# Rescheduling of the spatial-gating mix around the gate transposes and first attention scores, plus a transpose for the per-token scale

A Trainium2 kernel in raw Bass, reviewed for correctness before it was run.

## The reference

~~~python
import math
import jax, jax.numpy as jnp
from jax import lax
import numpy as np
D_MODEL = 1024
BATCH = 1
SEQ = 512
DEPTH = 2
MEM_LEN = 256
D_FF = 2816
D_CONV = 512
CONV_WIDTH = 31
D_SGU = 512
SGU_GROUPS = 4
SGU_CHUNK = 128
SGU_GROUP_DIM = D_SGU // SGU_GROUPS
NSA_HEADS = 8
NSA_KV_GROUPS = 2
NSA_HEADS_PER_GROUP = NSA_HEADS // NSA_KV_GROUPS
NSA_HEAD_DIM = 64
CMP_LEN = 32
CMP_STRIDE = 16
SEL_BLOCK = 64
TOP_N = 16
WINDOW = 512
Q_BLOCK = 128
X_HEADS = 4
X_HEAD_DIM = 128
N_BRANCHES = 3
NEG_INF = -1e30
FORCE_SCORE = 1e4
EPS = 1e-6
COLS_CONV = 2 * D_CONV
COLS_SGU = 2 * D_SGU
COLS_Q = NSA_HEADS * NSA_HEAD_DIM
COLS_KV = 3 * 2 * NSA_KV_GROUPS * NSA_HEAD_DIM
COLS_NSA_GATE = NSA_HEADS * 3
COLS_MERGE = N_BRANCHES * D_MODEL
IN_COLS = COLS_CONV + COLS_SGU + COLS_Q + COLS_KV + COLS_NSA_GATE + COLS_MERGE
SPLITS = [COLS_CONV,
          COLS_CONV + COLS_SGU,
          COLS_CONV + COLS_SGU + COLS_Q,
          COLS_CONV + COLS_SGU + COLS_Q + COLS_KV,
          COLS_CONV + COLS_SGU + COLS_Q + COLS_KV + COLS_NSA_GATE]
kernel_name = 'hybrid_conv_sgu_nsa_macaron_block'
def _rms_norm(x, g):
    xf = x.astype(jnp.float32)
    y = xf * lax.rsqrt(jnp.mean(xf * xf, axis=-1, keepdims=True) + EPS)
    return (y * g.astype(jnp.float32)).astype(x.dtype)
def _layer_norm(x, g, b):
    xf = x.astype(jnp.float32)
    mu = jnp.mean(xf, axis=-1, keepdims=True)
    var = jnp.mean(jnp.square(xf - mu), axis=-1, keepdims=True)
    y = (xf - mu) * lax.rsqrt(var + EPS)
    return (y * g.astype(jnp.float32) + b.astype(jnp.float32)).astype(x.dtype)
def _masked_softmax(s, mask):
    return jax.nn.softmax(jnp.where(mask, s, NEG_INF), axis=-1)
def _alibi_slopes(n):
    return jnp.asarray(2.0 ** (-8.0 * np.arange(1, n + 1) / n), dtype=jnp.float32)
def _swiglu(x, wi, wo):
    a, b = jnp.split(x @ wi, 2, axis=-1)
    return (jax.nn.silu(a) * b) @ wo
def _conv_module(z, w, bias, ln_g, ln_b):
    a, g = jnp.split(z, 2, axis=-1)
    h = a * jax.nn.sigmoid(g)
    h = lax.conv_general_dilated(h, w[:, None, :], window_strides=(1,),
                                 padding=[(CONV_WIDTH - 1, 0)],
                                 dimension_numbers=('NWC', 'WIO', 'NWC'),
                                 feature_group_count=D_CONV) + bias
    return jax.nn.silu(_layer_norm(h, ln_g, ln_b))
def _spatial_gating(z, norm_g, ws, b):
    B, T = z.shape[0], z.shape[1]
    u, v = jnp.split(jax.nn.gelu(z), 2, axis=-1)
    v = _rms_norm(v, norm_g).reshape(B, T // SGU_CHUNK, SGU_CHUNK, SGU_GROUPS, SGU_GROUP_DIM)
    mixed = jnp.einsum('gts,bcsgk->bctgk', jnp.tril(ws), v) + b.T[None, None, :, :, None]
    return u * mixed.reshape(B, T, D_SGU)
def _compress(x, idx, pe, w1, w2):
    B, G = x.shape[0], x.shape[2]
    blocks = x[:, idx] + pe[:, None, :]
    blocks = jnp.swapaxes(blocks, 2, 3).reshape(B, idx.shape[0], G, -1)
    return jax.nn.silu(blocks @ w1) @ w2
def _nsa(q, kv, gate_logits, q_g, k_g, cmp_pe, cmp_w1, cmp_w2):
    B, T = q.shape[0], q.shape[1]
    G, HG, dh = NSA_KV_GROUPS, NSA_HEADS_PER_GROUP, NSA_HEAD_DIM
    scale = 1.0 / math.sqrt(dh)
    slopes = _alibi_slopes(NSA_HEADS).reshape(G, HG)
    q = _rms_norm(q.reshape(B, T, G, HG, dh), q_g)
    kv = kv.reshape(B, T, 6, G, dh)
    k_cmp, v_cmp, k_sel, v_sel, k_win, v_win = (kv[:, :, i] for i in range(6))
    k_sel = _rms_norm(k_sel, k_g[1])
    k_win = _rms_norm(k_win, k_g[2])
    n_cmp = (T - CMP_LEN) // CMP_STRIDE + 1
    cmp_start = CMP_STRIDE * jnp.arange(n_cmp)
    cmp_idx = cmp_start[:, None] + jnp.arange(CMP_LEN)[None, :]
    cmp_end = cmp_start + CMP_LEN - 1
    kc = _rms_norm(_compress(k_cmp, cmp_idx, cmp_pe[0], cmp_w1[0], cmp_w2[0]), k_g[0])
    vc = _compress(v_cmp, cmp_idx, cmp_pe[1], cmp_w1[1], cmp_w2[1])
    n_sel = T // SEL_BLOCK
    n_top = min(TOP_N, n_sel)
    sel_start = SEL_BLOCK * jnp.arange(n_sel)
    overlap = ((cmp_start[:, None] < sel_start[None, :] + SEL_BLOCK)
               & (cmp_end[:, None] >= sel_start[None, :])).astype(jnp.float32)
    kb = k_sel.reshape(B, n_sel, SEL_BLOCK, G, dh).transpose(0, 3, 1, 2, 4)
    vb = v_sel.reshape(B, n_sel, SEL_BLOCK, G, dh).transpose(0, 3, 1, 2, 4)
    kp = jnp.pad(k_win, ((0, 0), (WINDOW, 0), (0, 0), (0, 0)))
    vp = jnp.pad(v_win, ((0, 0), (WINDOW, 0), (0, 0), (0, 0)))
    n_qb = T // Q_BLOCK
    qb = q.reshape(B, n_qb, Q_BLOCK, G, HG, dh).transpose(1, 0, 2, 3, 4, 5)
    gb = jax.nn.sigmoid(gate_logits).reshape(B, n_qb, Q_BLOCK, G, HG, 3).transpose(1, 0, 2, 3, 4, 5)
    gather = jax.vmap(jax.vmap(lambda blocks, ix: blocks[ix]))
    def block_fn(args):
        c, qc, gc = args
        t = c * Q_BLOCK + jnp.arange(Q_BLOCK)
        d_c = t[:, None] - cmp_end[None, :]
        m_c = d_c >= 0
        s_c = (jnp.einsum('bqghd,bngd->bghqn', qc, kc).astype(jnp.float32) * scale
               - slopes[:, :, None, None] * d_c.astype(jnp.float32))
        p_c = _masked_softmax(s_c, m_c) * m_c
        o_c = jnp.einsum('bghqn,bngd->bqghd', p_c.astype(vc.dtype), vc)
        imp = jnp.einsum('bghqn,nj->bgqj', p_c, overlap)
        cur = t // SEL_BLOCK
        j = jnp.arange(n_sel)
        forced = (j[None, :] == 0) | (j[None, :] == cur[:, None]) | (j[None, :] == cur[:, None] - 1)
        imp = jnp.where(sel_start[None, :] <= t[:, None], jnp.where(forced, FORCE_SCORE, imp), NEG_INF)
        top_val, top_idx = lax.top_k(imp, n_top)
        ks = gather(kb, top_idx)
        vs = gather(vb, top_idx)
        pos = top_idx[..., None] * SEL_BLOCK + jnp.arange(SEL_BLOCK)
        d_s = t[None, None, :, None, None] - pos
        m_s = (top_val > 0.5 * NEG_INF)[..., None] & (d_s >= 0)
        s_s = (jnp.einsum('bqghd,bgqnkd->bghqnk', qc, ks).astype(jnp.float32) * scale
               - slopes[:, :, None, None, None] * d_s[:, :, None].astype(jnp.float32))
        s_s = s_s.reshape(B, G, HG, Q_BLOCK, n_top * SEL_BLOCK)
        m_s = m_s.reshape(B, G, 1, Q_BLOCK, n_top * SEL_BLOCK)
        p_s = _masked_softmax(s_s, m_s)
        o_s = jnp.einsum('bghqm,bgqmd->bqghd', p_s.astype(vs.dtype),
                         vs.reshape(B, G, Q_BLOCK, n_top * SEL_BLOCK, dh))
        kw = lax.dynamic_slice_in_dim(kp, c * Q_BLOCK, Q_BLOCK + WINDOW, axis=1)
        vw = lax.dynamic_slice_in_dim(vp, c * Q_BLOCK, Q_BLOCK + WINDOW, axis=1)
        s_pos = c * Q_BLOCK - WINDOW + jnp.arange(Q_BLOCK + WINDOW)
        d_w = t[:, None] - s_pos[None, :]
        m_w = (d_w >= 0) & (d_w < WINDOW) & (s_pos[None, :] >= 0)
        s_w = (jnp.einsum('bqghd,bsgd->bghqs', qc, kw).astype(jnp.float32) * scale
               - slopes[:, :, None, None] * d_w.astype(jnp.float32))
        p_w = _masked_softmax(s_w, m_w)
        o_w = jnp.einsum('bghqs,bsgd->bqghd', p_w.astype(vw.dtype), vw)
        return gc[..., 0:1] * o_c + gc[..., 1:2] * o_s + gc[..., 2:3] * o_w
    out = lax.map(block_fn, (jnp.arange(n_qb), qb, gb))
    return out.transpose(1, 0, 2, 3, 4, 5).reshape(B, T, NSA_HEADS * dh)
def _memory_cross_attention(h, mem_n, wq, wkv, q_g, k_g, wo):
    B, T = h.shape[0], h.shape[1]
    M = mem_n.shape[1]
    q = _rms_norm((h @ wq).reshape(B, T, X_HEADS, X_HEAD_DIM), q_g)
    k, v = jnp.split(mem_n @ wkv, 2, axis=-1)
    k = _rms_norm(k.reshape(B, M, X_HEADS, X_HEAD_DIM), k_g)
    v = v.reshape(B, M, X_HEADS, X_HEAD_DIM)
    s = jnp.einsum('bthd,bmhd->bhtm', q, k).astype(jnp.float32) / math.sqrt(X_HEAD_DIM)
    p = jax.nn.softmax(s, axis=-1)
    o = jnp.einsum('bhtm,bmhd->bthd', p.astype(v.dtype), v)
    return o.reshape(B, T, X_HEADS * X_HEAD_DIM) @ wo
def setup_inputs(seed: int = 0) -> dict:
    key = jax.random.key(seed)
    ks = list(jax.random.split(key, 40))
    L = DEPTH
    dh = NSA_HEAD_DIM
    def nrm(shape, scale):
        return jax.random.normal(ks.pop(), shape, jnp.float32) * scale
    def gain(shape):
        return 1.0 + nrm(shape, 0.02)
    return {
        'x': nrm((BATCH, SEQ, D_MODEL), 1.0),
        'mem': nrm((BATCH, MEM_LEN, D_MODEL), 1.0),
        'norm_ffn1': gain((L, D_MODEL)),
        'ffn1_wi': nrm((L, D_MODEL, 2 * D_FF), D_MODEL ** -0.5),
        'ffn1_wo': nrm((L, D_FF, D_MODEL), D_FF ** -0.5),
        'norm_mix': gain((L, D_MODEL)),
        'w_in': nrm((L, D_MODEL, IN_COLS), D_MODEL ** -0.5),
        'conv_w': nrm((L, CONV_WIDTH, D_CONV), CONV_WIDTH ** -0.5),
        'conv_b': nrm((L, D_CONV), 0.02),
        'conv_ln_g': gain((L, D_CONV)),
        'conv_ln_b': nrm((L, D_CONV), 0.02),
        'conv_out': nrm((L, D_CONV, D_MODEL), D_CONV ** -0.5),
        'sgu_norm': gain((L, D_SGU)),
        'sgu_ws': nrm((L, SGU_GROUPS, SGU_CHUNK, SGU_CHUNK), SGU_CHUNK ** -0.5),
        'sgu_b': nrm((L, SGU_GROUPS, SGU_CHUNK), 0.02),
        'sgu_out': nrm((L, D_SGU, D_MODEL), D_SGU ** -0.5),
        'nsa_q_norm': gain((L, dh)),
        'nsa_k_norm': gain((L, 3, dh)),
        'cmp_pe': nrm((L, 2, CMP_LEN, dh), 0.1),
        'cmp_w1': nrm((L, 2, CMP_LEN * dh, dh), (CMP_LEN * dh) ** -0.5),
        'cmp_w2': nrm((L, 2, dh, dh), dh ** -0.5),
        'nsa_out': nrm((L, NSA_HEADS * dh, D_MODEL), (NSA_HEADS * dh) ** -0.5),
        'w_out': nrm((L, D_MODEL, D_MODEL), D_MODEL ** -0.5),
        'norm_xattn': gain((L, D_MODEL)),
        'mem_norm': gain((L, D_MODEL)),
        'xq': nrm((L, D_MODEL, X_HEADS * X_HEAD_DIM), D_MODEL ** -0.5),
        'xkv': nrm((L, D_MODEL, 2 * X_HEADS * X_HEAD_DIM), D_MODEL ** -0.5),
        'xq_norm': gain((L, X_HEAD_DIM)),
        'xk_norm': gain((L, X_HEAD_DIM)),
        'xo': nrm((L, X_HEADS * X_HEAD_DIM, D_MODEL), (X_HEADS * X_HEAD_DIM) ** -0.5),
        'norm_ffn2': gain((L, D_MODEL)),
        'ffn2_wi': nrm((L, D_MODEL, 2 * D_FF), D_MODEL ** -0.5),
        'ffn2_wo': nrm((L, D_FF, D_MODEL), D_FF ** -0.5),
    }
def reference(x, mem, norm_ffn1, ffn1_wi, ffn1_wo, norm_mix, w_in,
              conv_w, conv_b, conv_ln_g, conv_ln_b, conv_out,
              sgu_norm, sgu_ws, sgu_b, sgu_out,
              nsa_q_norm, nsa_k_norm, cmp_pe, cmp_w1, cmp_w2, nsa_out,
              w_out, norm_xattn, mem_norm, xq, xkv, xq_norm, xk_norm, xo,
              norm_ffn2, ffn2_wi, ffn2_wo):
    h = x
    for l in range(DEPTH):
        h = h + 0.5 * _swiglu(_rms_norm(h, norm_ffn1[l]), ffn1_wi[l], ffn1_wo[l])
        n = _rms_norm(h, norm_mix[l])
        z = n @ w_in[l]
        z_conv, z_sgu, z_q, z_kv, z_ngate, z_merge = jnp.split(z, SPLITS, axis=-1)
        y_a = _conv_module(z_conv, conv_w[l], conv_b[l], conv_ln_g[l], conv_ln_b[l]) @ conv_out[l]
        y_b = _spatial_gating(z_sgu, sgu_norm[l], sgu_ws[l], sgu_b[l]) @ sgu_out[l]
        y_c = _nsa(z_q, z_kv, z_ngate, nsa_q_norm[l], nsa_k_norm[l],
                   cmp_pe[l], cmp_w1[l], cmp_w2[l]) @ nsa_out[l]
        g_a, g_b, g_c = jnp.split(jax.nn.sigmoid(z_merge), N_BRANCHES, axis=-1)
        h = h + (g_a * y_a + g_b * y_b + g_c * y_c) @ w_out[l]
        h = h + _memory_cross_attention(_rms_norm(h, norm_xattn[l]), _rms_norm(mem, mem_norm[l]),
                                        xq[l], xkv[l], xq_norm[l], xk_norm[l], xo[l])
        h = h + 0.5 * _swiglu(_rms_norm(h, norm_ffn2[l]), ffn2_wi[l], ffn2_wo[l])
    return h
_drawn_inputs = setup_inputs
def setup_inputs(seed=0):
    import zlib
    import numpy as np
    out = dict(_drawn_inputs(seed))
    spreads = {}
    factors = {'norm_ffn1': 4.579,
     'norm_mix': 3.71,
     'conv_b': 3.375,
     'conv_ln_g': 5.616,
     'conv_ln_b': 6.84,
     'sgu_norm': 8.0,
     'sgu_b': 6.235,
     'nsa_q_norm': 8.0,
     'nsa_k_norm': 8.0,
     'norm_xattn': 8.0,
     'mem_norm': 8.0,
     'xq_norm': 8.0,
     'xk_norm': 8.0,
     'norm_ffn2': 5.43}
    for name, (base, spread) in spreads.items():
        noise = np.random.default_rng([zlib.crc32(name.encode()), seed]).standard_normal(out[name].shape)
        drawn = base * np.exp(spread * noise) if base else spread * noise
        out[name] = __import__('jax').numpy.asarray(drawn.astype(out[name].dtype))
    for name, factor in factors.items():
        out[name] = (out[name] * factor).astype(out[name].dtype)
    return out
~~~

## The kernel before

This version passed the check below.

Parts that the change does not touch are left out, as marked.

~~~python
from contextlib import ExitStack
import concourse.bass as bass
from concourse import mybir
F32 = mybir.dt.float32
F32R = mybir.dt.float32r
BF16 = mybir.dt.bfloat16
ALU = mybir.AluOpType
ACT = mybir.ActivationFunctionType
AX_X = mybir.AxisListType.X
P = 128
EPS = 1e-6
NEG = -1e30
def trunk(nc, x, mem, norm_ffn1, ffn1_wi, ffn1_wo, norm_mix, w_in, conv_w, conv_b, conv_ln_g,
          conv_ln_b, conv_out, sgu_norm, sgu_ws, sgu_b, sgu_out, nsa_q_norm, nsa_k_norm, cmp_pe,
          cmp_w1, cmp_w2, nsa_out, w_out, norm_xattn, mem_norm, xq, xkv, xq_norm, xk_norm, xo,
          norm_ffn2, ffn2_wi, ffn2_wo, out):
    _, T, D = x.shape
    L = norm_ffn1.shape[0]
    M = mem.shape[1]
    F = ffn1_wo.shape[1]
    CONV_W, DC = conv_w.shape[1:]
    GROUPS, CHUNK = sgu_b.shape[1:]
    DS = sgu_norm.shape[1]
    DH = nsa_q_norm.shape[1]
    XDH = xq_norm.shape[1]
    CMP_LEN = cmp_pe.shape[2]
    HEADS = nsa_out.shape[1] // DH
    KVG = 2
    CMP_STRIDE = CMP_LEN // 2
    NCMP = (T - CMP_LEN) // CMP_STRIDE + 1
    assert T == 512 and D == 1024 and DC == 512 and DS == 512 and CHUNK == P and GROUPS == 4
    assert DH == 64 and HEADS == 8 and XDH == P and M == 256 and F % P == 0 and NCMP == 31
    KD = D // P
    KB = DC // P
    TT = T // P
    FT = F // P
    C_SGU, C_Q = 2 * DC, 2 * DC + 2 * DS
    C_KV = C_Q + HEADS * DH
    C_NG = C_KV + 6 * KVG * DH
    C_MG = C_NG + 3 * HEADS
    PAIRS = HEADS // KVG
    NG = 3 * HEADS
    slope = [2.0 ** (-8.0 * (h + 1) / HEADS) for h in range(HEADS)]
    CH = [8, 8, FT - 16]
    FFN = 2 * FT + 3 * KD
    U_MIX = FFN
    U_CONV = U_MIX
    U_KV = U_CONV + 8
    U_Q0 = U_KV + 6
    U_SGU = U_Q0 + 1
    U_Q1 = U_SGU + 8
    U_NG = U_Q1 + 1
    U_QP2 = U_NG + 2
    U_G = U_QP2 + 2
    U_XKV = U_G + 48
    U_WO = U_XKV + 8
    U_XQ = U_WO + 8
    U_XO = U_XQ + 4
    U_F2 = U_XO + 4
    U = U_F2 + FFN
    assert U % 4 == 0
    ctx = ExitStack()
    with ctx:
        def sb(name, shape, dt=F32):
            return ctx.enter_context(nc.sbuf_tensor(name, shape, dt))
# ... lines 66 to 77 left out
        VW = DH + 1
# ... lines 79 to 121 left out
        NP_ROWS = 126
        NPAR = NP_ROWS + 4 * CONV_W
# ... lines 124 to 126 left out
        TP = T + CONV_W - 1
        cin = convb[:, 0:4 * TP].rearrange("p (j t) -> p j t", j=4)
        cacc = convb[:, 4 * TP:4 * TP + 4 * T].rearrange("p (j t) -> p j t", j=4)
        HL = CMP_LEN // 2
# ... lines 131 to 155 left out
        P_CB, P_LG, P_LB, P_SG = 40, 44, 48, 52
        P_XQ, P_XK, P_NQ, P_NK, P_PE, P_CW = 56, 57, 58, 59, 62, NP_ROWS
        def col(c, rows=slice(0, P)):
            return par[rows, c:c + 1]
        pg = ctx.enter_context(nc.psum_tensor("pg", [P, 4, T], F32))
        pA = ctx.enter_context(nc.psum_tensor("pA", [P, 4, T], F32))
        pS, pT, pO = pA[:, 0:2, :], pA[:, 2, :], pA[:, 3, :]
        NSTAT = 16
        COLS = (3, 0, 2, 1)
        NS = PAIRS * TT
        RING = 2
# ... lines 167 to 178 left out
        EXTRA = {3: "q2", 4: "mean", 6: "var", 10: "q3"}
        EXTRA_AT = {3: 4, 4: 4, 6: 5, 10: 3}
# ... lines 181 to 187 left out
        TURN_AT = {2: (0, 3), 3: (0, 3, 6), 4: (0, 3, 6, 11), 5: (0, 3, 6, 10, 12)}
        VALUE_AT = {2: {8: (0, 1)}, 3: {8: (0, 1), 11: (2,)}, 4: {8: (0, 1), 16: (2, 3)},
                    5: {8: (0, 1), 14: (2, 3), 17: (4,)}}
        STEP = {key: n for n, key in enumerate(order)}
        GRP = {key: n for n, key in enumerate(seq)}
        NSTEP, NGRP = len(STEP), len(GRP)
# ... lines 194 to 202 left out
        SLOT = {key: n for n, key in enumerate(slots)}
        NSC = len(SLOT)
# ... lines 205 to 214 left out
        XSTEP = {key: n for n, key in enumerate(
# ... lines 216 to 220 left out
        def sig(name, per_layer, lead=0):
            rises[name] = (per_layer, lead)
            return ctx.enter_context(nc.semaphore(name))
# ... lines 224 to 312 left out
        consts = ctx.enter_context(nc.semaphore("consts"))
        pro_ld = ctx.enter_context(nc.semaphore("pro_ld"))
        pro_par = ctx.enter_context(nc.semaphore("pro_par"))
        pro_tr = ctx.enter_context(nc.semaphore("pro_tr"))
        pro_cp = ctx.enter_context(nc.semaphore("pro_cp"))
        fin_tr = ctx.enter_context(nc.semaphore("fin_tr"))
        fin0_tr = sig("fin0_tr", 0)
        fin0_cp = sig("fin0_cp", 0)
        fin_act = ctx.enter_context(nc.semaphore("fin_act"))
        fin_dve = ctx.enter_context(nc.semaphore("fin_dve"))
        FIN = (fin_act, fin_act, fin_dve, fin_act)
        def fin_count(n):
            return FIN[:n + 1].count(FIN[n])
        stored = ctx.enter_context(nc.semaphore("stored"))
        pconst = ctx.enter_context(nc.semaphore("pconst"))
        block = ctx.enter_context(nc.Block())
        BR = {"B": 4, "A": 0, "C": 4}
        CT = 0
        BRANCH = (1, 0, 2)
# ... lines 332 to 473 left out
        def _(pool):
            pool.sem_inc(split_l, risen(split_l, 0, 0))
            pool.memset(ident[:, :], 0.0)
            pool.memset(ones[:, :], 1.0)
            pool.memset(bdon[:, :], 0.0)
            pool.memset(tri[:, :], 1.0)
# ... lines 480 to 484 left out
            pool.iota(tab[:, :], pattern=[[1, T]], base=-(T - P), channel_multiplier=-1,
                      allow_small_or_imprecise_dtypes=True)
            pool.iota(tabc[:, :, :], pattern=[[-P, 4], [CMP_STRIDE, NCMP]], base=CMP_LEN - 1,
                      channel_multiplier=-1, allow_small_or_imprecise_dtypes=True)
            pool.drain().then_inc(pconst, 1)
            pool.wait_ge(pconst, 1)
# ... lines 491 to 544 left out
        def _(pe):
            mm = pe.matmul
            def unit(l, u, i, kt, rh, rl, n=T, before=None, between=None):
                s = u % 4
# ... lines 549 to 551 left out
                for k in range(kt):
                    if before:
                        before(k)
                    mm(o, wH[:, s, k, :], rh(k), start=(k == 0), stop=False)
                    if between:
                        between()
                    mm(o, wH[:, s, k, :], rl(k), start=False, stop=False)
                    if between:
                        between()
                    last = mm(o, wL[:, s, k, :], rh(k), start=False, stop=(k == kt - 1))
                    if k == kt - 1:
                        last.then_inc(unit_mm, 1)
                    if between:
                        between()
            def by_token(l, u0, done, behind=()):
                for i in range(4):
                    u = u0 + i
                    pe.wait_ge(split_l, risen(split_l, l, u + 1))
                    for a in range(TT):
# ... lines 571 to 574 left out
                        for h in range(2):
                            k = 2 * i + h
                            high = wH[:, u % 4, 4 * h:4 * h + 4, :].rearrange("p a c -> p (a c)")
                            low = wL[:, u % 4, 4 * h:4 * h + 4, :].rearrange("p a c -> p (a c)")
                            mm(o, gxH[:, k, at], high, start=(k == 0), stop=False)
                            mm(o, gxL[:, k, at], high, start=False, stop=False)
                            last = mm(o, gxH[:, k, at], low, start=False, stop=(k == KD - 1))
                        if a == TT - 1:
                            last.then_inc(unit_mm, 1)
# ... lines 584 to 587 left out
            def stat(l, s, weights, n=T):
                pe.wait_ge(stat_in, risen(stat_in, l, s + 1 if s < 6 else s))
                mm(pO[:, 0:n], weights[:, :], sacc[:, 0:n], start=True, stop=True)\
                    .then_inc(stat_mm, 1)
            def within(n, piece):
# ... lines 593 to 603 left out
            def ffn(l, u, f, n_norm, s_norm):
                ft = 0
                for ch, n in enumerate(CH):
                    first = 0
                    if ch == 0:
                        for c in range(4):
                            unit(l, u + c, 0, KD, gH, gL,
                                 before=norm_ready(l, n_norm) if c == 0 else None,
                                 between=within(14, lambda: stat(l, s_norm, ones))
                                 if c == 1 and s_norm else None)
                            if c == 1 and s_norm == 0:
                                stat(l, s_norm, ones)
                        first = 1
                    with pe.Fori(first, n // 2) as i:
# ... lines 618 to 622 left out
                    for m in range(KD):
                        unit(l, u + m, 0, n, lambda k: hH[:, k, :], lambda k: hL[:, k, :],
                             before=hid if m == 0 else None)
                        if f == 1 and l == L - 1 and ch == len(CH) - 1 and m == 5:
                            pe.wait_ge(evac, risen(evac, l, u + 4))
                            for a in range(TT):
                                for k in range(4):
                                    last = turn(pA[:, a, k * P:(k + 1) * P],
                                                xT[:, k, a * P:(a + 1) * P])
                            last.then_inc(fin0_tr, 1)
                    u += KD
                    ft += n
            def turn(dst, src, k=P):
                return pe.transpose(dst, src, ident[0:k, 0:k])
            pe.sem_inc(unit_mm, risen(unit_mm, 0, 0))
            pe.wait_ge(consts, 1)
            pe.wait_ge(pro_ld, 16 * TT)
            for k in range(KD):
                if k >= 4:
                    pe.wait_ge(pro_cp, k - 4 + 1)
                for a in range(TT):
                    last = turn(pg[:, k % 4, a * P:(a + 1) * P], xnat[:, a, k * P:(k + 1) * P])
                last.then_inc(pro_tr, 1)
                if k == 4:
                    pe.wait_ge(pro_par, 16 * (11 + 8))
                    for l in range(L):
                        last = turn(pT[:, l * P:l * P + NP_ROWS], ctab[0:NP_ROWS, l, :], NP_ROWS)
                    last.then_inc(pro_tr, 1)
            for l in range(L):
                ffn(l, 0, 0, 0, 0)
                def v_rows(n):
                    pe.wait_ge(t_free, risen(t_free, l, n + 1))
                    pe.wait_ge(evac, risen(evac, l, U_KV + 4 + 2 * n))
                    for a in range(TT):
                        last = turn(pT[:, a * P:(a + 1) * P], tb[:, n, a * P:(a + 1) * P])
                    last.then_inc(v_tr, 1)
                pe.wait_ge(small, risen(small, l, 16 * 19))
                turn(pA[:, 0, 0:4 * CONV_W], cwt[0:4 * CONV_W, :], 4 * CONV_W).then_inc(cw_tr, 1)
                unit(l, U_CONV, 0, KD, gH, gL, before=norm_ready(l, 1))
                unit(l, U_CONV + 1, 0, KD, gH, gL)
                unit(l, U_CONV + 2, 0, KD, gH, gL, between=within(6, lambda: stat(l, 1, ones)))
                for g in range(GROUPS):
                    last = turn(pT[:, g * P:(g + 1) * P], wsn[:, g, :])
                last.then_inc(ws_tr, 1)
                for j in range(3, 8):
                    unit(l, U_CONV + j, 0, KD, gH, gL)
                pe.wait_ge(rs_ok, risen(rs_ok, l, 1))
                for a in range(TT):
                    last = mm(pO[:, a:a + 1], rstd[0:1, a * P:(a + 1) * P], ones[0:1, 0:1],
                              start=True, stop=True)
                last.then_inc(rs_mm, 1)
                for j in range(4):
                    unit(l, U_KV + j, 0, KD, gH, gL)
                unit(l, U_KV + 4, 0, KD, gH, gL, between=within(6, lambda: stat(l, 2, bdon)))
                v_rows(0)
                unit(l, U_KV + 5, 0, KD, gH, gL)
                stat(l, 3, bdon)
                def cmp_ready(k):
                    if k == KD - 1:
                        pe.wait_ge(blk_in, risen(blk_in, l, 1))
                        pe.wait_ge(t_free, risen(t_free, l, 2))
                        pe.wait_ge(stat_rt, risen(stat_rt, l, 4))
                unit(l, U_Q0, 0, KD, gH, gL, before=cmp_ready)
                for i in range(2):
                    for j in range(CMP_LEN):
                        for g in range(KVG):
                            r = slice(g * DH, (g + 1) * DH)
                            last = mm(pA[r, 2 + g, 32 * i:32 * i + NCMP],
                                      w1[i][j // HL][r, j % HL, :], blk[i][r, j, :],
                                      start=(j == 0), stop=(j == CMP_LEN - 1))
                last.then_inc(cmp1, 1)
                def compressed():
                    pe.wait_ge(cmp_act, risen(cmp_act, l, 1))
                    for g in range(KVG):
                        r = slice(g * DH, (g + 1) * DH)
                        mm(pA[r, 3, 0:NCMP], w2[r, 0, :], hc[r, 0, 0:NCMP], start=True, stop=True)
                    for g in range(KVG):
                        r = slice(g * DH, (g + 1) * DH)
                        last = mm(pA[0:NCMP, 3 - g, P:P + DH], hc[r, 1, 0:NCMP],
                                  w2[r, 1, :], start=True, stop=True)
                    last.then_inc(cmp2, 1)
                def key_norm():
                    stat(l, 4, bdon, NCMP)
                    v_rows(1)
                by_token(l, U_SGU, v_mm,
                         (compressed, key_norm, lambda: stat(l, 5, bdon)))
                for j in range(4, 8):
                    unit(l, U_SGU + j, 0, KD, gH, gL)
                unit(l, U_Q1, 0, KD, gH, gL)
# ... lines 712 to 715 left out
                def gates_turned():
                    pe.wait_ge(t_free, risen(t_free, l, 3))
                    pe.wait_ge(ng_sig, risen(ng_sig, l, 1))
                    for a in range(TT):
                        last = turn(pT[:, a * P:(a + 1) * P], hb[:, a * P:(a + 1) * P])
                    last.then_inc(ng_tr, 1)
                def mixed(c):
                    if c == 0:
                        pe.wait_ge(vn, risen(vn, l, 1))
# ... lines 725 to 727 left out
                    for g in range(GROUPS):
                        last = mm(pO[:, g * P:(g + 1) * P], vG[:, c, g * P:(g + 1) * P],
                                  wsT[:, g, :], start=True, stop=True)
                    last.then_inc(sg_mm, 1)
                def scores(key):
# ... lines 733 to 735 left out
                    if isinstance(key, str):
                        j = int(key[1:])
                        pe.wait_ge(q_ok, risen(q_ok, l, j + 1))
                        for c in range(TT):
                            for e in range(KVG):
                                h = slice(e * DH, (e + 1) * DH)
                                last = mm(pS[:, e, 32 * c:32 * c + NCMP],
                                          qT[h, j, c * P:(c + 1) * P], kcn[h, 0:NCMP],
                                          start=True, stop=True)
                    else:
                        s, b = key
                        j, c = pair_col(s)
                        n = (c + 1) * P
                        for e in range(KVG):
                            h = slice(e * DH, (e + 1) * DH)
                            last = mm(pS[:, e, 0:n], qT[h, j, c * P:(c + 1) * P], kT[h, b, 0:n],
                                      start=True, stop=True)
                    last.then_inc(s_mm, 1)
                def t_bank(key):
# ... lines 755 to 760 left out
                def turned(s, g):
# ... lines 762 to 768 left out
                    for x, (b, k) in enumerate(groups(s)[g]):
                        for e in range(KVG):
                            at = slice((2 * x + e) * P, (2 * x + e + 1) * P)
                            if b < 2:
                                last = turn(bank[:, at], probs(s)[:, b, e, k * P:(k + 1) * P])
                            else:
                                last = turn(bank[0:NCMP, at], pc[:, j % 2, e, c, 0:NCMP])
                    last.then_inc(st_mm, 1)
                def values(s, g):
                    j, c = pair_col(s)
                    n = GRP[s, g]
                    pe.wait_ge(st_out, risen(st_out, l, STEP[s, g] + 1))
                    if n == 0:
                        pe.wait_ge(sg_out, risen(sg_out, l, TT))
                    elif s % TT == 0 and g == 0:
                        if j == 1:
                            pe.wait_ge(o_st, risen(o_st, l, 1))
                        else:
                            pe.wait_ge(c_l, risen(c_l, l, j))
                    all_of_step = entries(s)
                    for x, (b, k) in enumerate(groups(s)[g]):
                        for e in range(KVG):
                            at = slice((2 * x + e) * P, (2 * x + e + 1) * P)
                            o = pO[e * DH:(e + 1) * DH, c * P:(c + 1) * P]
                            if b < 2:
                                v, p = vt[:, k, 2 * b + e, 0:DH], pt[:, n % RING, at]
                            else:
                                v, p = vcs[0:NCMP, e, 0:DH], pt[0:NCMP, n % RING, at]
                            last = mm(o, v, p, start=((b, k) == all_of_step[0]),
                                      stop=((b, k) == all_of_step[-1]))
                    last.then_inc(pv, 1)
                def middle(key, s):
                    bank = t_bank(key)
                    pe.wait_ge(stat_in, risen(stat_in, l, s))
                    weights = bdon if key in ("q2", "q3") else ones
                    mm(bank[:, :], weights[:, :], sacc[:, :], start=True, stop=True)\
                        .then_inc(st_mm, 1)
                def gate(n, between=None):
                    unit(l, gate_unit(n), 0, KD, gH, gL, between=between)
                def branch(n, between=None):
                    br = "BAC"[n // 8]
                    def ready(k):
                        if br == "C":
                            pe.wait_ge(c_l, risen(c_l, l, k + 1))
                        else:
                            pe.wait_ge(br_l, risen(br_l, l, (0 if br == "B" else 4) + k + 1))
                    unit(l, branch_unit_of(n), 0, KB, lambda k: hH[:, BR[br] + k, :],
                         lambda k: hL[:, BR[br] + k, :], before=ready if n % 8 == 0 else None,
                         between=between)
                def opening(p):
                    if p in (1, 5, 9, 11):
                        mixed((1, 5, 9, 11).index(p))
                    if p == 2:
                        scores("c0")
                    if p == 7:
                        gates_turned()
                    if p == 8:
                        scores((0, 0))
                    if p == 13:
                        scores((0, 1))
                def attention(i, p):
                    n = len(groups(i - 1))
                    if p in TURN_AT[n]:
                        turned(i - 1, TURN_AT[n].index(p))
                    elif i in EXTRA and p == 3 * EXTRA_AT[i]:
                        middle(EXTRA[i], {"q2": 8, "mean": 9, "var": 10, "q3": 11}[EXTRA[i]])
                    elif p in (1, 8):
                        if i < NS:
                            scores((i, p // 8))
                    elif p == 16:
                        if i % TT == TT - 1 and f"c{i // TT + 1}" in SLOT:
                            scores(f"c{i // TT + 1}")
                    for g in VALUE_AT[n].get(p, ()):
                        values(i - 1, g)
                def every(step, piece):
                    done = [0]
                    def between():
                        done[0] += 1
                        if done[0] % step == 0:
                            piece(done[0] // step - 1)
                    return between
                between = every(4, opening)
                unit(l, U_QP2, 0, KD, gH, gL, between=between)
                unit(l, U_QP2 + 1, 0, KD, gH, gL, between=between)
                gate(0, between)
                gate(1, between)
                for i in range(1, NS + 1):
                    between = every(2, lambda p: attention(i, p))
                    branch(i - 1, between)
                    gate(i + 1, between)
                for n in range(NS, 24):
# ... lines 860 to 862 left out
                    if n == 21:
                        pe.wait_ge(mem_sc, risen(mem_sc, l, 1))
                        for i in range(4):
                            for k in range(2):
                                for a in range(2):
                                    at = (2 * k + a) * P
                                    kk = 2 * i + k
                                    last = turn(pA[:, i, at:at + P],
                                                memn[:, a, kk * P:(kk + 1) * P])
                            last.then_inc(mem_tr, 1)
                def mem_ready(k):
                    pe.wait_ge(mem_l, risen(mem_l, l, k // 2 + 1))
                def xv_turned(i):
# ... lines 876 to 878 left out
                    for a in range(2):
                        for hh in range(2):
                            last = turn(pT[:, (2 * a + hh) * P:(2 * a + hh + 1) * P],
                                        tb[:, i, hh * M + a * P:hh * M + (a + 1) * P])
                    last.then_inc(xv_tr, 1)
                for h in range(8):
                    unit(l, U_XKV + h, 0, KD, lambda k: memH[:, k, :], lambda k: memL[:, k, :], n=M,
                         before=mem_ready if h == 0 else None)
                    if h == 4:
                        stat(l, 12, ones)
                    if h == 6:
                        xv_turned(0)
                def m_ready(k):
                    pe.wait_ge(m_l, risen(m_l, l, k + 1))
                for m in range(8):
                    unit(l, U_WO + m, 0, KD, lambda k: merged_tile(hH, gxH, k),
                         lambda k: merged_tile(hL, gxL, k), before=m_ready if m == 0 else None)
                    if m == 0:
                        stat(l, 13, ones)
                        xv_turned(1)
                def x_bank(key):
# ... lines 900 to 905 left out
                def x_norms(h):
                    bank = x_bank(("z", h))
                    if h == 0:
                        pe.wait_ge(stat_in, risen(stat_in, l, 14))
                        for c in range(TT):
                            mm(bank[:, c:c + 1], sacc[:, c * P:(c + 1) * P], ones[:, 0:1],
                               start=True, stop=True)
                    pe.wait_ge(x_sq, risen(x_sq, l, h + 1))
                    for c in range(TT):
                        last = mm(bank[:, 4 + c:5 + c], sq[:, h % 2, c * P:(c + 1) * P],
                                  ones[:, 0:1], start=True, stop=True)
                    last.then_inc(xst_mm, 1)
                def x_scores(h):
# ... lines 919 to 923 left out
                    for c in range(TT):
                        last = mm(pS[:, c // 2, c % 2 * M:(c % 2 + 1) * M],
                                  qT[:, h, c * P:(c + 1) * P], kx[:, h, :], start=True, stop=True)
                    last.then_inc(xs_mm, 1)
                def x_turned(h, a):
                    bank = x_bank((h, a))
                    pe.wait_ge(x_p, risen(x_p, l, h + 1))
                    for c in range(TT):
                        last = turn(bank[:, c * P:(c + 1) * P],
                                    xP[:, h % 2, c, a * P:(a + 1) * P])
                    last.then_inc(xst_mm, 1)
                def x_values(h):
                    if h:
                        pe.wait_ge(xo_l, risen(xo_l, l, h))
                    for a in range(2):
                        pe.wait_ge(xst_out, risen(xst_out, l, XSTEP[h, a] + 1))
                        last = mm(pO, vx[:, a, h, :], xpt[:, a, :], start=(a == 0), stop=(a == 1))
                    last.then_inc(xpv, 1)
                def beside_queries(j, p):
# ... lines 943 to 959 left out
                def xo_tile(m, ks):
# ... lines 961 to 968 left out
                    for k in ks:
                        mm(o, wH[:, s, at + k, :], hH[:, k, :], start=(k == 0), stop=False)
                        mm(o, wH[:, s, at + k, :], hL[:, k, :], start=False, stop=False)
                        last = mm(o, wL[:, s, at + k, :], hH[:, k, :], start=False, stop=(k == 3))
                        if k == 3:
                            last.then_inc(xo_mm if m < 4 else unit_mm, 1)
# ... lines 975 to 994 left out
            for a in range(TT):
                for k in range(4):
                    last = turn(pg[:, a, k * P:(k + 1) * P], xT[:, 4 + k, a * P:(a + 1) * P])
                last.then_inc(fin_tr, 1)
        @block.scalar
        def _(act):
# ... lines 1001 to 1050 left out
            def root(l, s, dst, scale, n=T):
                act.wait_ge(stat_mm, risen(stat_mm, l, mm_index(s) + 1))
                act.activation(dst[:, 0:n], pO[:, 0:n], ACT.Sqrt, bias=eps[:, 0:1],
                               scale=scale).then_inc(stat_rt, 1)
            def ffn(l, u, last_norm, lead=0):
# ... lines 1056 to 1099 left out
            for l in range(L):
# ... lines 1101 to 1197 left out
                def pair_high(j):
# ... lines 1199 to 1201 left out
                    act.wait_ge(pv, risen(pv, l, GRP[last_group(TT * j + TT - 1)] + 1))
                    copy(hH[:, BR["C"] + j, :], pO).then_inc(c_h, 1)
                def conv_high(k):
                    copy(hH[:, BR["A"] + k, :], cacc[:, k, :]).then_inc(br_h, 1)
# ... lines 1206 to 1219 left out
                for i in range(1, NS + 1):
                    n = len(groups(i - 1))
                    if i == 5:
                        act.wait_ge(pv, risen(pv, l, GRP[last_group(3)] + 1))
                        copy(qT[:, 0, :], pO).then_inc(o_st, 1)
                        act.drain()
                    if i == 9:
# ... lines 1227 to 1333 left out
                def x_high(h):
                    act.wait_ge(xpv, risen(xpv, l, h + 1))
                    copy(hH[:, h, :], pO).then_inc(xo_h, 1)
                ahead(l, U_XQ)
                x_square(0)
# ... lines 1339 to 1377 left out
        def _(dve):
# ... lines 1379 to 1382 left out
            def scaled(dst, l, u, by=None):
                bank = ready(l, u)
                return TTt(dst, bank, rstd[:, :] if by is None else by, ALU.mult).then_inc(evac, 1)
            def stat_given(s):
                dve.drain().then_inc(stat_in, 1)
# ... lines 1388 to 1429 left out
            def ffn(l, u, f, last_norm):
                ft = 0
                for ch, n in enumerate(CH):
                    with dve.Fori(0, n // 2) as i:
                        for c in range(2):
                            hid = f * FT + ft + c + 1 + 2 * i
                            bank = ready(l, u + 2 * c, i)
                            TTt(tb[:, 0, :], bank, rstd[:, :], ALU.mult).then_inc(evac, 1)
                            dve.wait_ge(silu, risen(silu, l, hid))
                            TTt(sr, sil, rstd[:, :], ALU.mult)
# ... lines 1440 to 1483 left out
            for l in range(L):
                root_of(l, 0, rstd)
                ffn(l, 0, 0, (1, gx_high, gx_low, G_MIX))
                dve.wait_ge(cw_tr, risen(cw_tr, l, 1))
                dve.tensor_copy(par[:, NP_ROWS:NPAR], pA[:, 0, 0:4 * CONV_W])
                root_of(l, 1, rstd)
                dve.drain().then_inc(rs_ok, 1)
                def squares(src, n=T):
# ... lines 1492 to 1545 left out
                dve.wait_ge(rs_mm, risen(rs_mm, l, 1))
                dve.tensor_copy(rsN[:, :], pO[:, 0:TT]).then_inc(rs_in, 1)
                conv(5)
                scaled(kvc[:, 1, :], l, U_KV + 1)
# ... lines 1550 to 1608 left out
                conv(4)
                conv(len(held), True)
                dve.drain().then_inc(q_ok, 1)
                scaled(hb, l, U_NG)
                scaled(sr, l, U_NG + 1)
                dve.drain()
                TTt(sr, sr, hb, ALU.add).then_inc(ng_in, 1)
                def mixed(c):
                    dve.wait_ge(sg_mm, risen(sg_mm, l, c + 1))
                    t = (sil, sr)[c % 2]
                    TTt(t, pO, bbc[:, :, :].rearrange("p g t -> p (g t)"), ALU.add)
                    dve.drain()
                    uc = uG[:, :, c * P:(c + 1) * P]
                    TTt(uc, uc, t.rearrange("p (g t) -> p g t", g=4), ALU.mult)\
                        .then_inc(sg_out, 1)
                def maxes_c(j):
# ... lines 1625 to 1634 left out
                    m = nbc[:, :, :].rearrange("p e c -> p (e c)")
                    dve.tensor_reduce(m, t, AX_X, ALU.max, negate=True)
                    dve.drain()
                    m = bass.AP(tensor=m.tensor, offset=m.offset,
# ... lines 1639 to 1670 left out
                def weigh(s):
                    j, c = pair_col(s)
                    dve.wait_ge(p_exp, risen(p_exp, l, 2 * s + 2))
                    dve.reciprocal(wv[:, s % 2, :, :], dn[:, s % 2, :, :])
                    dve.drain()
                    g = gates[:, c, 3 * j + 1:3 * j + 2]
                    g = bass.AP(tensor=g.tensor, offset=g.offset,
                                ap=[g.ap[0], [1, 2], [3 * PAIRS, KVG]])
                    TTt(wv[:, s % 2, :, :], wv[:, s % 2, :, :], g, ALU.mult).then_inc(wt_in, 1)
                    if s >= NS // 2:
                        dve.drain()
                        for e in range(KVG):
                            t = probs(s)[:, 1, e, 0:(c + 1) * P]
                            last = TS(t, t, wv[:, s % 2, 1, e:e + 1], None, ALU.mult)
                        last.then_inc(p_in_dve, 1)
                def gate(n):
                    scaled(tb[:, n % 2, :], l, gate_unit(n))
                def branch(n):
                    m, u = n % 8, branch_unit_of(n)
                    dve.wait_ge(mg_sig, risen(mg_sig, l, n + 1))
                    t = mrg[:, m, :] if n < 8 else (hb, sr)[n % 2]
                    bank = ready(l, u)
                    STT(t, tb[:, n % 2, :], 1.0, bank, ALU.add, ALU.mult).then_inc(evac, 1)
                    if n < 8:
                        return
                    dve.drain()
                    last = TTt(mrg[:, m, :], mrg[:, m, :], t, ALU.add)
                    if n >= 16:
                        last.then_inc(m_in, 1)
                def low(name, first, part=range(KB)):
                    src = uG if name == "B" else cacc
                    for k in part:
                        dve.wait_ge(br_h, risen(br_h, l, first + k + 1))
                        TTt(hL[:, BR[name] + k, :], src[:, k, :],
                            hH[:, BR[name] + k, :].bitcast(F32), ALU.subtract).then_inc(br_l, 1)
                def pair_low(j):
                    dve.wait_ge(c_h, risen(c_h, l, j + 1))
                    TTt(hL[:, BR["C"] + j, :], qT[:, 0, :] if j == 0 else pO,
                        hH[:, BR["C"] + j, :].bitcast(F32), ALU.subtract).then_inc(c_l, 1)
                maxes_c(0)
                mixed(0)
                scaled(qT[:, 2, :], l, U_QP2)
                dve.wait_ge(ng_tr, risen(ng_tr, l, 1))
                TS(gates[:, :, :], pT[:, :].rearrange("p (a c) -> p a c", a=4)[:, :, 0:NG], 0.5,
                   0.5, ALU.mult, ALU.add)
                dve.drain()
                cmp0 = gates[:, 0, 0:NG:3]
                TS(cmp0, cmp0, valid[:, 0:1], None, ALU.mult).then_inc(t_free, 1)
                maxes(0, 0)
                mixed(1)
                scaled(qT[:, 3, :], l, U_QP2 + 1)
                mixed(2)
                maxes(0, 1)
                mixed(3)
                dve.drain()
                weigh(0)
                low("B", 0)
                dve.wait_ge(gelu, risen(gelu, l, 4))
                gate(0)
                weigh_c(0)
                def middle_out(key):
                    dve.wait_ge(st_mm, risen(st_mm, l, STEP[key] + 1))
                    if key == "mean":
                        last = TS(sil, pT, -1.0 / DC, None, ALU.mult)
                    else:
                        last = TS(rv[:, :], pT, 1.0 / (DC if key == "var" else DH), EPS, ALU.mult,
                                  ALU.add)
                    last.then_inc(st_out, 1)
                def late_pair(j):
                    dve.wait_ge(mid_rt, risen(mid_rt, l, {2: 1, 3: 3}[j]))
                    dve.reciprocal(rv[:, :], rv[:, :])
                    dve.drain()
                    STT(qT[:, j, :], qT[:, j, :], g8[:, j:j + 1], rv[:, :], ALU.mult, ALU.mult)
                    dve.drain().then_inc(q_ok, 1)
                def centred(k):
                    TTt(cacc[:, k, :], cacc[:, k, :], sil, ALU.add)
                def squared(k):
                    dve.drain()
                    TTt(sacc[:, :] if k == 0 else hb, cacc[:, k, :], cacc[:, k, :], ALU.mult)
                    dve.drain()
                    if k:
                        TTt(sacc[:, :], sacc[:, :], hb, ALU.add)
                for i in range(1, NS + 1):
                    if i == 9:
                        pair_low(0)
                        pair_low(1)
                    if i == 13:
                        pair_low(2)
                    if i < NS:
                        maxes(i, 0)
                    gate(i)
# ... lines 1762 to 1893 left out
                def x_max(h):
                    dve.wait_ge(xs_mm, risen(xs_mm, l, h + 1))
                    for half in range(2):
                        dve.tensor_reduce(xnm[:, h, 2 * half:2 * half + 2],
                                          pS[:, half, :].rearrange("p (c m) -> p c m", c=2),
                                          AX_X, ALU.max, negate=True)
                    dve.wait_ge(x_rt, risen(x_rt, l, h + 1))
                    dve.reciprocal(xsc[:, h, :], xsc[:, h, :])
# ... lines 1902 to 1912 left out
                def x_low(h):
                    dve.wait_ge(xo_h, risen(xo_h, l, h + 1))
                    TTt(hL[:, h, :], pO, hH[:, h, :].bitcast(F32), ALU.subtract).then_inc(xo_l, 1)
                x_query(0)
                x_mean(0)
# ... lines 1918 to 1935 left out
                def xo_update(k):
# ... lines 1937 to 1940 left out
                    TTt(xT[:, k, :], pg[:, (U_XO + k) % 4, :], xT[:, k, :], ALU.add)\
                        .then_inc(xo_ev if k < 4 else evac, 1)
                norm(l, 3, gx_high, gx_low, G_F2, xo_update, True)
                root_of(l, 15, rstd)
                par_of(l + 1)
                ffn(l, U_F2, 1, (4, gx_high, gx_low, G_F1) if l < L - 1 else None)
# ... lines 1947 to 1951 left out
_INS = ['x', 'mem', 'norm_ffn1', 'ffn1_wi', 'ffn1_wo', 'norm_mix', 'w_in', 'conv_w', 'conv_b',
# ... lines 1953 to 1955 left out
def kernel(**inputs):
# ... lines 1957 to 1962 left out
    for name in _INS:
        a = np.ascontiguousarray(inputs[name])
        arrays[f"in_{name}"] = a
        args.append(nc.dram_tensor(f"in_{name}", a.shape, mybir.dt.from_np(a.dtype),
                                   kind="ExternalInput").ap())
    shape = arrays["in_x"].shape
    args.append(nc.dram_tensor("out_y", shape, F32, kind="ExternalOutput").ap())
# ... lines 1970 to 1973 left out
~~~

## The change

The change tightens the stretch where the spatial-gating matmuls share the PE and DVE with the query projections, the NSA gate transposes and the first attention scores. The four `mixed` matmul groups are spread more evenly over the `opening` slots, at 1, 5, 10 and 15. The DVE sequence is reordered to consume them in the order the PE produces them, so `pO` is released sooner. Separately, the four one-row matmuls against `ones` that turn `rstd` into a per-token column become PE transposes through `ident[0:1, 0:1]`.

~~~diff
--- before.py
+++ after.py
@@ -667,10 +667,9 @@
                 for j in range(3, 8):
                     unit(l, U_CONV + j, 0, KD, gH, gL)
                 pe.wait_ge(rs_ok, risen(rs_ok, l, 1))
                 for a in range(TT):
-                    last = mm(pO[:, a:a + 1], rstd[0:1, a * P:(a + 1) * P], ones[0:1, 0:1],
-                              start=True, stop=True)
+                    last = turn(pO[:, a:a + 1], rstd[0:1, a * P:(a + 1) * P], 1)
                 last.then_inc(rs_mm, 1)
                 for j in range(4):
                     unit(l, U_KV + j, 0, KD, gH, gL)
                 unit(l, U_KV + 4, 0, KD, gH, gL, between=within(6, lambda: stat(l, 2, bdon)))
@@ -815,10 +814,10 @@
                     unit(l, branch_unit_of(n), 0, KB, lambda k: hH[:, BR[br] + k, :],
                          lambda k: hL[:, BR[br] + k, :], before=ready if n % 8 == 0 else None,
                          between=between)
                 def opening(p):
-                    if p in (1, 5, 9, 11):
-                        mixed((1, 5, 9, 11).index(p))
+                    if p in (1, 5, 10, 15):
+                        mixed((1, 5, 10, 15).index(p))
                     if p == 2:
                         scores("c0")
                     if p == 7:
                         gates_turned()
@@ -1706,21 +1705,21 @@
                 def pair_low(j):
                     dve.wait_ge(c_h, risen(c_h, l, j + 1))
                     TTt(hL[:, BR["C"] + j, :], qT[:, 0, :] if j == 0 else pO,
                         hH[:, BR["C"] + j, :].bitcast(F32), ALU.subtract).then_inc(c_l, 1)
+                mixed(0)
                 maxes_c(0)
-                mixed(0)
                 scaled(qT[:, 2, :], l, U_QP2)
+                mixed(1)
                 dve.wait_ge(ng_tr, risen(ng_tr, l, 1))
                 TS(gates[:, :, :], pT[:, :].rearrange("p (a c) -> p a c", a=4)[:, :, 0:NG], 0.5,
                    0.5, ALU.mult, ALU.add)
                 dve.drain()
                 cmp0 = gates[:, 0, 0:NG:3]
                 TS(cmp0, cmp0, valid[:, 0:1], None, ALU.mult).then_inc(t_free, 1)
                 maxes(0, 0)
-                mixed(1)
+                mixed(2)
                 scaled(qT[:, 3, :], l, U_QP2 + 1)
-                mixed(2)
                 maxes(0, 1)
                 mixed(3)
                 dve.drain()
                 weigh(0)
~~~

## The check

The check is the build for the chip, then a run in the instruction-level simulator with its race detector on. The run must end, and the outputs must be finite and agree with the reference within bounds. The ways it can end:

A. it passes
B. a data race: two accesses to the same memory (SBUF, PSUM or DRAM) that nothing orders, a PSUM bank conflict among them
C. a semaphore race: a wait that different increments can meet, or an increment or clear that is not ordered with a wait and can change what the wait sees
D. deadlock or hang: instructions wait on each other for ever, whether the build finds the cycle, the simulator stops, or the run times out
E. NaN or inf turns up in an output or on the way
F. wrong values: finite, but they differ from the reference by more than the check allows
G. a read of memory that was never written or still holds another tile's data, or an access out of bounds
H. the build refuses the kernel: no space, an operand or instruction that the hardware rules do not allow, or a check of the builder such as low-precision accumulation
I. the chip stops the program with an error

## The review, before the run

**Scratch `sr` (least trusted place).**
- DVE fills it with the gate logits: `TTt(sr, sr, hb, ALU.add).then_inc(ng_in, 1)`.
- The next stage raises `ng_sig`, and `gates_turned` then transposes `hb`. So the ACT step between must read `sr` and write `hb`. Its code is not shown, but no other source fits.
- `mixed(c)` writes `t = (sil, sr)[c % 2]`, so `mixed(1)` overwrites `sr`.
- Before the change, `mixed(1)` came after `dve.wait_ge(ng_tr, risen(ng_tr, l, 1))`. `ng_tr` is raised by `gates_turned`, which itself waits for `ng_sig`. That chain ordered the ACT read before the overwrite.
- Now `mixed(1)` sits above the `ng_tr` wait. Between `ng_in` and its write, DVE passes only `sg_mm` 1, the `c0` scores, `unit_mm` of `U_QP2` and `sg_mm` 2.

**Can the PE supply the missing order?**
- `every(4, opening)` over 24 callbacks per unit gives p = 0..5 inside `U_QP2`, 6..11 in `U_QP2 + 1`, 12..17 in gate 0 and 18..23 in gate 1.
- `mixed(1)` is issued at p = 5, right after the last matmul of `U_QP2`. The PE first waits for `ng_sig` at p = 7, which is too late.
- `mixed(0)` waits for `vn`, and `scores("c0")` waits for `q_ok`, which DVE raised before `ng_in`.
- `U_QP2` needs its weight split. With four weight slots (`s = u % 4`), that split can finish before the gate logits exist.
- An indirect order would need something the PE waits for, such as `vn` or the `U_QP2` split, to come after the gate activation. Hidden lines could hold that, but it would stall the PE and is unlikely.
- The ACT read will usually finish early, because a whole unit of matmuls runs in between. A detector of unordered accesses should still flag the pair.

**`sil`.** `mixed(0)` now precedes `maxes_c(0)`. It still waits for `sg_mm` 1, and the PE already issued `mixed(0)` before `c0`. No visible reader loses its order.

**`pO`.** It has one writer at a time. `mixed(c)` appears to wait for the previous `sg_out`, through partly hidden lines. The `scores` write `pS`, and the units write the `pg` banks. The first `values` waits for `sg_out` at `TT`. The new slots 10 and 15 lie inside the 24 pieces, so all four groups are issued.

**Deadlock.**
- PE order is now mixed 0, c0, mixed 1, gates, (0,0), mixed 2, end of `U_QP2 + 1`, (0,1), mixed 3.
- DVE order is mixed 0, maxes c0, `U_QP2`, mixed 1, gates, maxes (0,0), mixed 2, `U_QP2 + 1`, maxes (0,1), mixed 3.
- The two agree, with no visible cycle. Evacuation order and every count (`sg_mm` 4, `sg_out` 4, `evac`, `t_free`) are unchanged.

**Same-engine hazards on DVE.** Each `mixed` keeps its internal `dve.drain()`, and the `drain` before `weigh(0)` remains. `mixed(2)` stands between the two `maxes` calls as a separator, where `mixed(1)` and `mixed(2)` stood before.

**The transpose.**
- Input is [1, 128], identity [1, 1], output [128, 1] in fp32 PSUM. These are the shapes of the old matmul with `ones[0:1, 0:1]`.
- `turn` is already used with `k` of 124 and 126.
- The Trainium skill (PSUM page) confines the paired-slot hazard of transposes to 1- and 2-byte elements. The fp32 single-column output is therefore sound.
- Nothing accumulates in `pO` across the four transposes. `rs_mm` still rises once, and `ident` is ready behind `consts`.

**Numerics and initialisation.** The transposed values are the same, and no buffer is read before it is written. If the overwrite of `sr` really came first, the NSA gates would be wrong, but the race would be reported before that.

Chances: A 0.24, B 0.65, C 0.01, D 0.03, E 0.01, F 0.03, G 0.01, H 0.02, I 0.00.

Forecast: B.

## The result

The version failed with a data race.

~~~text
RaceCondition: Single-core race (core 0)
WRITE(tmp3) without proper synchronization with prior op READ(tmp3) which is Activation instruction #220, but this WRITE is only synchronized with Activation instructions through #218.
Prior Instruction I-14851 : ACT Activation wait:S[ng_in]>=1 out=[dt.float32@tmp3_set+1024:[[1536, 128], [1, 512]]] in=[dt.float32@tmp3_set+512:[[1536, 128], [1, 512]], 0, 0.5, 0] func=ActivationFunctionType.Tanh  update:S[ng_sig]++1
Current Instruction I-18184 : DVE TensorTensor wait:S[sg_mm]>=2 out=[dt.float32@tmp3_set+512:[[1536, 128], [1, 512]]] in=[dt.float32@pA_set+1536:[[2048, 128], [1, 512]], dt.float32@bbc_set:[[512, 128], [1, 512]]] op=AluOpType.add 
~~~

## The repair

A later version passed the same check. Against the failing version:

~~~diff
--- before.py
+++ after.py
@@ -1608,19 +1608,19 @@
                 conv(4)
                 conv(len(held), True)
                 dve.drain().then_inc(q_ok, 1)
                 scaled(hb, l, U_NG)
                 scaled(sr, l, U_NG + 1)
                 dve.drain()
                 TTt(sr, sr, hb, ALU.add).then_inc(ng_in, 1)
                 def mixed(c):
                     dve.wait_ge(sg_mm, risen(sg_mm, l, c + 1))
-                    t = (sil, sr)[c % 2]
+                    t = (sil, sq[:, 1, :])[c % 2]
                     TTt(t, pO, bbc[:, :, :].rearrange("p g t -> p (g t)"), ALU.add)
                     dve.drain()
                     uc = uG[:, :, c * P:(c + 1) * P]
                     TTt(uc, uc, t.rearrange("p (g t) -> p g t", g=4), ALU.mult)\
                         .then_inc(sg_out, 1)
                 def maxes_c(j):
                     t = pc[:, j % 2, :, :, 0:NCMP]
                     if j >= 2:
                         dve.wait_ge(st_mm, risen(st_mm, l, STEP[last_group(TT * j - TT - 1)] + 1))
~~~

## Why

**The fault.** `mixed(1)` was moved, in the DVE sequence, above `dve.wait_ge(ng_tr, risen(ng_tr, l, 1))`. That wait was what ordered its scratch write behind an ACT read.

The scratch is `sr`. DVE sums the gate logits into it with `TTt(sr, sr, hb, ALU.add).then_inc(ng_in, 1)`. The tool message shows the consumer: an ACT `Tanh` that waits for `ng_in`, reads `tmp3_set+512`, writes `tmp3_set+1024` and raises `ng_sig`. Since `ng_sig` gates the transposes of `hb` in `gates_turned`, +512 is `sr` and +1024 is `hb`.

The flagged write is a DVE add with `S[sg_mm]>=2`, reading `pA_set+1536` and `bbc`. `pO` is `pA[:, 3, :]`, and 3 × 512 = 1536, so this is the first add of `mixed`. Count 2 means c = 1, and `(sil, sr)[c % 2]` then selects `sr`. Both waits carry first-layer counts.

**The order lost.** Before the change the chain was:
- ACT reads `sr` and raises `ng_sig`;
- PE waits for `ng_sig` in `gates_turned` and raises `ng_tr`;
- DVE waits for `ng_tr`, and only later runs `mixed(1)`.

After the change none of the waits that DVE passes between `ng_in` and the write, the last of them on `sg_mm`, carries such an order. On the PE, `U_QP2` makes 8 × 3 = 24 callbacks, and `every(4, opening)` turns them into p = 0 to 5. So `mixed(1)` is issued at p = 5 and `gates_turned` at p = 7. The `sg_mm` increment comes from a PE that has not yet waited for `ng_sig`. The message agrees: DVE is synchronised with ACT only through #218, and the read is #220.

`mixed(3)` also wrote `sr`, but it stayed below the `ng_tr` wait.

**The repair.** The one changed line is `t = (sil, sq[:, 1, :])[c % 2]`. Odd values of c no longer write `sr`, so `Tanh` keeps its input without any new wait. This removes the conflict; it does not hide it. It requires `sq[:, 1, :]` to be free during all of `mixed`. The visible uses by the name `sq` lie in the cross-attention, other uses are in lines left out, and the passing run reported no conflict there.

The repair leaves the rest of the change in place: the transposes of `rstd` into `pO`, the slots `(1, 5, 10, 15)`, and `mixed(0)` ahead of `maxes_c(0)`. They passed with it, so none of them caused the failure. The slot of `mixed(1)` was 5 before and after, so the new slots did not bring the fault about either.

Moving `mixed(1)` back below the `ng_tr` wait would also restore the order, but that is not run with the new slots.

**Not settled.** The message names the read as the prior operation, so it does not show a wrong value in this run. Which wait gave DVE its knowledge of ACT through #218 is not shown. The size of the time margin is not shown either.

## On a chip

It could do harm: the engines run independent instruction streams ordered only by semaphores, as the Trainium skill's architecture page states, and nothing in the code holds the DVE write behind the ACT read. If ACT ran late, `Tanh` would take spatial-gating sums for gate logits and the NSA gates would be finite but wrong. How often that would happen is not run; on DVE `mixed(0)`, `maxes_c(0)` and the scaling of `U_QP2` lie between `ng_in` and the write.

## The review in hindsight

The review named the cause and chose the right letter. The deciding step was to ask what the moved call had stood behind: "Before the change, `mixed(1)` came after `dve.wait_ge(ng_tr, risen(ng_tr, l, 1))`", followed by which scratch buffer c = 1 selects and who still reads it.

It then tried to close the gap through the PE, counting p = 0 to 5 inside `U_QP2` and finding the `ng_sig` wait only at p = 7, "which is too late". That count ruled out an order through `gates_turned`; an order through `vn` or the weight split in hidden lines it could only call unlikely.

The ACT step was not printed. The review inferred that it reads `sr` and writes `hb`, and the tool message confirms this as a `Tanh` from +512 to +1024. The transposes, the new slots and `mixed(0)` ahead of `maxes_c(0)`, which it cleared, stayed in the version that passed. One remark goes past the printed code: that "a whole unit of matmuls runs in between". No printed wait holds the start of `U_QP2` behind `ng_in`, so the PE may run part or all of that unit earlier.

## What to carry to other kernels

When a call is moved above a semaphore wait, list every buffer it writes, scratch included, and find the last reader on another engine. The wait may have been ordering a reader that its name does not mention: here a wait for transposed gates also protected the logits scratch. To see whether another wait supplies the order, count on the signalling engine which waits it has passed when it raises the semaphore. Another scratch buffer can remove such a conflict without a new wait, but check that semaphores already order that buffer's own earlier and later accesses against the new ones; being idle at that time is not enough.
